# A change to a kernel

A Trainium2 kernel in Tile. Each change is traced through the code before it is run; then its result is given, and at the end why.

## The reference

~~~python
import jax, jax.numpy as jnp
from jax import lax
import numpy as np
D_MODEL = 2048
BATCH = 1
SEQ = 256
DEPTH = 2
DEC_BATCH = 8
DEC_SEQ = 4
PAST_LEN = 2048
PAGE_SIZE = 128
N_META = 16
D_A = D_MODEL // 2
D_B = D_MODEL // 2
K_A = 31
K_B = 3
D_IN_EVEN = 2 * D_A + 3 * D_B
POOL_WINDOWS = (2, 4, 8, 16)
N_POOL_GROUPS = 4
D_POOL = D_MODEL // N_POOL_GROUPS
POOL_BUF = 15
D_FF = 4 * D_MODEL
N_EVEN = (DEPTH + 1) // 2
N_ODD = DEPTH // 2
EPS = 1e-6
kernel_name = "hybrid_conv_pool_decoder_step"
def rmsnorm(x, g):
    xf = x.astype(jnp.float32)
    y = xf * lax.rsqrt(jnp.mean(xf * xf, axis=-1, keepdims=True) + EPS)
    return (y * g.astype(jnp.float32)).astype(x.dtype)
def layernorm(x, g, b):
    xf = x.astype(jnp.float32)
    mu = jnp.mean(xf, axis=-1, keepdims=True)
    xc = xf - mu
    y = xc * lax.rsqrt(jnp.mean(xc * xc, axis=-1, keepdims=True) + EPS)
    return (y * g.astype(jnp.float32) + b.astype(jnp.float32)).astype(x.dtype)
def causal_dwconv(x_ext, w):
    c = x_ext.shape[-1]
    return lax.conv_general_dilated(
        x_ext, w[:, None, :].astype(x_ext.dtype), window_strides=(1,), padding='VALID',
        dimension_numbers=('NWC', 'WIO', 'NWC'), feature_group_count=c)
def even_mixer(h, buf_a, buf_b, w_in, conv_a_w, conv_a_b, ln_g, ln_b, conv_b_w, w_out):
    proj = jnp.einsum('nld,de->nle', h, w_in)
    a_val, a_gate, b_gate, c_gate, b_x = jnp.split(
        proj, [D_A, 2 * D_A, 2 * D_A + D_B, 2 * D_A + 2 * D_B], axis=-1)
    a = a_val * jax.nn.sigmoid(a_gate)
    a_ext = jnp.concatenate([buf_a, a], axis=1)
    a_conv = causal_dwconv(a_ext, conv_a_w) + conv_a_b.astype(a.dtype)
    a_out = jax.nn.silu(layernorm(a_conv, ln_g, ln_b))
    v = c_gate * b_x
    v_ext = jnp.concatenate([buf_b, v], axis=1)
    b_out = b_gate * causal_dwconv(v_ext, conv_b_w)
    y = jnp.einsum('nle,ed->nld', jnp.concatenate([a_out, b_out], axis=-1), w_out)
    return y, a_ext[:, -(K_A - 1):], v_ext[:, -(K_B - 1):]
def pool_mixer(h, buf, pos, w_groups, scale):
    l = h.shape[1]
    u_ext = jnp.concatenate([buf, h], axis=1)
    cs = jnp.cumsum(u_ext.astype(jnp.float32), axis=1)
    cs = jnp.pad(cs, ((0, 0), (1, 0), (0, 0)))
    end = cs[:, POOL_BUF + 1:]
    hf = h.astype(jnp.float32)
    outs = []
    for g, w in enumerate(POOL_WINDOWS):
        sl = slice(g * D_POOL, (g + 1) * D_POOL)
        start = cs[:, POOL_BUF + 1 - w:POOL_BUF + 1 - w + l, sl]
        cnt = jnp.minimum(pos + 1, w).astype(jnp.float32)[None, :, None]
        pooled = (end[..., sl] - start) / cnt - hf[..., sl]
        outs.append(jnp.einsum('nlc,cd->nld', pooled, w_groups[g].astype(jnp.float32)))
    y = jnp.concatenate(outs, axis=-1) * scale.astype(jnp.float32)
    return y.astype(h.dtype), u_ext[:, -POOL_BUF:]
def squared_relu_mlp(h, w_up, w_down):
    return jnp.einsum('nlf,fd->nld', jnp.square(jax.nn.relu(jnp.einsum('nld,df->nlf', h, w_up))), w_down)
def trunk(x, pos, bufs_a, bufs_b, bufs_p, norm_mix, norm_mlp, norm_final, w_in_even,
          conv_a_w, conv_a_b, ln_a_g, ln_a_b, conv_b_w, w_out_even, pool_w, pool_scale,
          w_mlp_up, w_mlp_down):
    new_a, new_b, new_p = [], [], []
    for layer in range(DEPTH):
        h = rmsnorm(x, norm_mix[layer])
        if layer % 2 == 0:
            e = layer // 2
            y, na, nb = even_mixer(h, bufs_a[e], bufs_b[e], w_in_even[e], conv_a_w[e], conv_a_b[e],
                                   ln_a_g[e], ln_a_b[e], conv_b_w[e], w_out_even[e])
            new_a.append(na)
            new_b.append(nb)
        else:
            o = layer // 2
            y, npool = pool_mixer(h, bufs_p[o], pos, pool_w[o], pool_scale[o])
            new_p.append(npool)
        x = x + y
        x = x + squared_relu_mlp(rmsnorm(x, norm_mlp[layer]), w_mlp_up[layer], w_mlp_down[layer])
    x = rmsnorm(x, norm_final)
    return x, jnp.stack(new_a), jnp.stack(new_b), jnp.stack(new_p)
def setup_inputs(seed: int = 0) -> dict:
    key = jax.random.key(seed)
    ks = jax.random.split(key, 20)
    def nrm(k, shape, scale):
        return jax.random.normal(k, shape, jnp.float32) * scale
    return {
        "x_prompt": nrm(ks[0], (BATCH, SEQ, D_MODEL), 1.0),
        "x_sample": nrm(ks[1], (DEC_BATCH, DEC_SEQ, D_MODEL), 1.0),
        "state_conv_a": nrm(ks[2], (N_EVEN, DEC_BATCH, K_A - 1, D_A), 0.5),
        "state_conv_b": nrm(ks[3], (N_EVEN, DEC_BATCH, K_B - 1, D_B), 0.5),
        "state_pool": nrm(ks[4], (N_ODD, DEC_BATCH, POOL_BUF, D_MODEL), 1.0),
        "meta_tokens": nrm(ks[5], (N_META, D_MODEL), 1.0),
        "norm_mix": 1.0 + nrm(ks[6], (DEPTH, D_MODEL), 0.02),
        "norm_mlp": 1.0 + nrm(ks[7], (DEPTH, D_MODEL), 0.02),
        "norm_final": 1.0 + nrm(ks[8], (D_MODEL,), 0.02),
        "w_in_even": nrm(ks[9], (N_EVEN, D_MODEL, D_IN_EVEN), D_MODEL ** -0.5),
        "conv_a_w": nrm(ks[10], (N_EVEN, K_A, D_A), K_A ** -0.5),
        "conv_a_b": nrm(ks[11], (N_EVEN, D_A), 0.02),
        "ln_a_g": 1.0 + nrm(ks[12], (N_EVEN, D_A), 0.02),
        "ln_a_b": nrm(ks[13], (N_EVEN, D_A), 0.02),
        "conv_b_w": nrm(ks[14], (N_EVEN, K_B, D_B), K_B ** -0.5),
        "w_out_even": nrm(ks[15], (N_EVEN, D_A + D_B, D_MODEL), (D_A + D_B) ** -0.5),
        "pool_w": nrm(ks[16], (N_ODD, N_POOL_GROUPS, D_POOL, D_POOL), D_POOL ** -0.5),
        "pool_scale": 1.0 + nrm(ks[17], (N_ODD, D_MODEL), 0.02),
        "w_mlp_up": nrm(ks[18], (DEPTH, D_MODEL, D_FF), D_MODEL ** -0.5),
        "w_mlp_down": nrm(ks[19], (DEPTH, D_FF, D_MODEL), D_FF ** -0.5),
    }
def reference(x_prompt, x_sample, state_conv_a, state_conv_b, state_pool, meta_tokens,
              norm_mix, norm_mlp, norm_final, w_in_even, conv_a_w, conv_a_b, ln_a_g, ln_a_b,
              conv_b_w, w_out_even, pool_w, pool_scale, w_mlp_up, w_mlp_down):
    params = (norm_mix, norm_mlp, norm_final, w_in_even, conv_a_w, conv_a_b, ln_a_g, ln_a_b,
              conv_b_w, w_out_even, pool_w, pool_scale, w_mlp_up, w_mlp_down)
    dt = x_prompt.dtype
    meta = jnp.broadcast_to(meta_tokens.astype(dt)[None], (BATCH, N_META, D_MODEL))
    xp = jnp.concatenate([meta, x_prompt], axis=1)
    pos_p = jnp.arange(N_META + SEQ, dtype=jnp.int32)
    zeros_a = [jnp.zeros((BATCH, K_A - 1, D_A), dt) for _ in range(N_EVEN)]
    zeros_b = [jnp.zeros((BATCH, K_B - 1, D_B), dt) for _ in range(N_EVEN)]
    zeros_p = [jnp.zeros((BATCH, POOL_BUF, D_MODEL), dt) for _ in range(N_ODD)]
    yp, new_conv_a_prompt, new_conv_b_prompt, new_pool_prompt = trunk(
        xp, pos_p, zeros_a, zeros_b, zeros_p, *params)
    y_prompt = yp[:, N_META:]
    pos_s = PAST_LEN + jnp.arange(DEC_SEQ, dtype=jnp.int32)
    bufs_a = [state_conv_a[e] for e in range(N_EVEN)]
    bufs_b = [state_conv_b[e] for e in range(N_EVEN)]
    bufs_p = [state_pool[o] for o in range(N_ODD)]
    y_sample, new_conv_a_sample, new_conv_b_sample, new_pool_sample = trunk(
        x_sample, pos_s, bufs_a, bufs_b, bufs_p, *params)
    return (y_prompt, y_sample, new_conv_a_prompt, new_conv_b_prompt, new_pool_prompt,
            new_conv_a_sample, new_conv_b_sample, new_pool_sample)
_drawn_inputs = setup_inputs
def setup_inputs(seed=0):
    import zlib
    import numpy as np
    out = dict(_drawn_inputs(seed))
    spreads = {}
    factors = {'norm_mlp': 2.711,
     'norm_final': 2.865,
     'conv_a_b': 3.691,
     'ln_a_g': 6.508,
     'ln_a_b': 7.031,
     'pool_scale': 6.081}
    for name, (base, spread) in spreads.items():
        noise = np.random.default_rng([zlib.crc32(name.encode()), seed]).standard_normal(out[name].shape)
        drawn = base * np.exp(spread * noise) if base else spread * noise
        out[name] = __import__('jax').numpy.asarray(drawn.astype(out[name].dtype))
    for name, factor in factors.items():
        out[name] = (out[name] * factor).astype(out[name].dtype)
    return out
~~~

## The kernel

This version passes the check below.

~~~python
from contextlib import ExitStack
import numpy as np
import concourse.bacc as bacc
import concourse.bass as bass
import concourse.tile as tile
from concourse import mybir
from concourse.bass_utils import run_bass_kernel_spmd
from concourse.masks import make_identity
F32 = mybir.dt.float32
F32R = mybir.dt.float32r
AF = mybir.ActivationFunctionType
ALU = mybir.AluOpType
P = 128
D = 2048
NK = D // P
DFF = 4 * D
NMETA, SEQ, NB, NS = 16, 256, 8, 4
TP = NMETA + SEQ
T = TP + NB * NS
TE = T + NB * NS
T1 = T - NMETA
KA, KB = 31, 3
EA = KA - 1 + NS
EB = KB - 1 + NS
XA = KA - 1 + TP
XB = KB - 1 + TP
NI = 8
PB = 15
EP = PB + NS
NBLK = 4
CT, HT, WB = 16, 8, 5
WARM = 9
ST_AT, NI_AT = 24, (52, 60)
LN_AT = (56, 84, 92)
NM_AT = ((60, 66), (96, 104))
NP_AT = (12, 16)
EPS = 1e-6
def grouped(ks, ms, first):
    ks, ms = list(ks), list(ms)
    order = [(k, m) for k in ks for m in ms[:first]]
    return order + [(k, m) for m in ms[first:] for k in ks]
def in_proj_columns():
    a = [[i, NI + i] for i in range(NI)]
    b = [[2 * NI + i, 3 * NI + i, 4 * NI + i] for i in range(NI)]
    order = a[0] + a[1]
    for i in range(NI):
        order += (a[i + 2] if i + 2 < NI else []) + b[i]
    return order
IN_ORDER = grouped(range(NK), in_proj_columns(), 4)
OUT_B_ORDER = grouped(range(NI, NK), range(NK), 6)
OUT_A_ORDER = grouped(range(NI), range(NK), 6)
OUT_ORDER = OUT_B_ORDER + OUT_A_ORDER
GROUPS = (3, 2, 1, 0)
POOL_ORDER = [
    (g, k, m) for g in GROUPS for k, m in grouped(range(4), range(4), 4 if g == GROUPS[0] else 0)
]
CHANNELS = [tuple(range(NK)), [4 * g + k for g in GROUPS for k in range(4)]]
def up_order(layer, j):
    return grouped(CHANNELS[layer], range(j * CT, (j + 1) * CT), UP_FIRST[layer] if j == 0 else 0)
def down_order(layer, j):
    return grouped(range(j * CT, (j + 1) * CT), CHANNELS[1 - layer], 4)
UP_FIRST = (4, 7)
UP_ORDER, DOWN_ORDER = (
    [[x for j in range(NBLK) for x in order(layer, j)] for layer in range(2)]
    for order in (up_order, down_order)
)
C_NMIX, C_NMLP, C_NFIN = 0, 2 * NK, 4 * NK
C_CAB = 5 * NK
C_LNG, C_LNB = C_CAB + NI, C_CAB + 2 * NI
C_PSC = C_LNB + NI
C_CBW = C_PSC + NK
C_CAW = C_CBW + NI * KB
NPAR = C_CAW + NI * KA
def view(ap, dims, offset=0):
    return bass.AP(ap.tensor, ap.offset + offset, [list(ap.ap[0])] + dims)
def trunk(
    tc, xT, par, sa, sb, sp, w_in, w_out, w_pool, w_up, w_down, o_y, o_cap, o_cas, o_cbp, o_cbs,
    o_pold, o_pnew,
):
    nc = tc.nc
    act, dve, pe = nc.scalar, nc.vector, nc.tensor
    ctx = ExitStack()
    const = ctx.enter_context(tc.tile_pool(name="const", bufs=1))
    wpool = ctx.enter_context(tc.tile_pool(name="wpool", bufs=2))
    tmp = ctx.enter_context(tc.tile_pool(name="tmp", bufs=2))
    psum = ctx.enter_context(tc.tile_pool(name="psum", bufs=8, space=bass.MemoryType.PSUM))
    def bank(name):
        return psum.tile([P, 512], F32, tag="mm", name=name)
    pt = const.tile([P, NPAR], F32, name="pt")
    x = const.tile([P, NK, T], F32, name="x")
    ident = const.tile([P, P], F32, name="ident")
    ones = const.tile([P, P], F32, name="ones")
    inv_d = const.tile([P, 1], F32, name="inv_d")
    inv_a = const.tile([P, P], F32, name="inv_a")
    r = [const.tile([P, T], F32, name=f"r{i}") for i in range(2)]
    def halves(pool, name, n):
        return [
            tuple(pool.tile([P, n], F32R, name=f"{name}{p}{k}", bufs=1) for p in "hl")
            for k in range(8)
        ]
    S0, S1, S2 = halves(const, "s0", T), halves(const, "s1", TE), halves(const, "s2", T)
    X0 = S0 + S1
    YC = S0 + S2
    U = S0 + S2
    def pcol(c):
        return pt[:, c : c + 1]
    def split(hi, lo, v, pin=None):
        a = act.copy(hi, v)
        b = dve.tensor_tensor(out=lo, in0=v, in1=hi.bitcast(F32), op=ALU.subtract)
        if pin:
            pin(a)
            pin(b)
    chunks = []
    for w, n in ((w_in, len(IN_ORDER)), (w_out, len(OUT_ORDER))):
        chunks += [w[c] for c in range(n // CT)]
    for layer in range(2):
        if layer:
            chunks += [w_pool[c] for c in range(4)]
        for j in range(NBLK):
            for w in (w_up, w_down):
                chunks += [w[layer][c] for c in range(j * NK, (j + 1) * NK)]
    loaded, ready = [], {}
    LOADS = 4
    def load(upto, parts=(CT,)):
        while len(loaded) < min(upto, len(chunks)):
            c = len(loaded)
            wt = wpool.tile([P, CT * P], F32, tag="wt", name=f"wt{c}", bufs=3)
            loaded.append(wt)
            at = 0
            for n in parts:
                s = slice(at * P, (at + n) * P)
                nc.sync.dma_start(wt[:, s], chunks[c][:, s])
                at += n
                yield
    def run(steps):
        for _ in steps:
            pass
    def feed(upto, parts=(HT,), pin=None):
        while len(ready) < min(upto, len(chunks) * (CT // HT)):
            h = len(ready)
            c, part = divmod(h, CT // HT)
            wh = wpool.tile([P, HT * P], F32R, tag="wh", name=f"wh{h}", bufs=WB)
            wl = wpool.tile([P, HT * P], F32R, tag="wl", name=f"wl{h}", bufs=WB)
            at = 0
            for n in parts:
                s = slice(at * P, (at + n) * P)
                src = loaded[c][:, (part * HT + at) * P : (part * HT + at + n) * P]
                at += n
                with tc.high_priority(None if pin else 800):
                    split(wh[:, s], wl[:, s], src, pin)
                yield
            if part == CT // HT - 1:
                loaded[c] = None
            ready[h] = (wh, wl)
    tiles_done = [0]
    def product(order, moving, n, evac, n_k, hooks={}, hold=True):
        acc, seen, waiting = {}, {}, []
        last = max(hooks) if hooks and hold else 0
        for q, (k, m) in enumerate(order):
            t = tiles_done[0]
            tiles_done[0] += 1
            h, at = divmod(t, HT)
            if at == 0:
                run(load(t // CT + 1 + LOADS))
                run(feed(h + 1 + WB))
            if q in hooks:
                hooks[q]()
            if q >= last:
                for m2 in waiting:
                    evac(m2, acc.pop(m2)[:, :n])
                waiting.clear()
            if m not in acc:
                acc[m] = bank(f"mm{t}")
                seen[m] = 0
            wh, wl = (v[:, at * P : (at + 1) * P] for v in ready[h])
            xh, xl = moving(k)
            for i, (a, b) in enumerate(((wh, xh), (wh, xl), (wl, xh))):
                pe.matmul(
                    acc[m][:, :n],
                    a,
                    b,
                    start=seen[m] == 0 and i == 0,
                    stop=seen[m] == n_k - 1 and i == 2,
                )
            seen[m] += 1
            if seen[m] == n_k:
                if q < last:
                    waiting.append(m)
                else:
                    evac(m, acc.pop(m)[:, :n])
    def scale_x(m, cols, g0, dst, pin=None):
        xm = x[:, m, cols]
        n = xm.shape[-1]
        hi, lo = dst[m][0][:, :n], dst[m][1][:, :n]
        a = act.activation(hi, xm, AF.Copy, scale=pcol(g0 + m))
        b = dve.scalar_tensor_tensor(
            out=lo, in0=xm, scalar=pcol(g0 + m), in1=hi.bitcast(F32), op0=ALU.mult, op1=ALU.subtract
        )
        if pin:
            pin(a)
            pin(b)
        return (a if pin else b).ins
    def square(v, s2, first, by=dve):
        n = v.shape[-1]
        if first:
            act.activation(s2[:, :n], v, AF.Square)
        else:
            sq = tmp.tile([P, T], F32, tag="sq", name="sq")[:, :n]
            act.activation(sq, v, AF.Square)
            by.tensor_tensor(out=s2[:, :n], in0=s2[:, :n], in1=sq, op=ALU.add)
    def new_sum():
        return tmp.tile([P, T], F32, tag="ssum", name="ssum")
    def rsqrt_mean(sums, n, inv, name):
        q = n // 4
        mean = bank(f"{name}_mean")
        for i, v in enumerate(sums):
            for c in range(4):
                pe.matmul(
                    mean[:q, c : c + 1], v[:, c * q : (c + 1) * q], inv[:, :1],
                    start=i == 0 and c == 0, stop=i == len(sums) - 1 and c == 3,
                )
        w = [tmp.tile([P, 4], F32, tag=f"n{i}", name=f"{name}{i}")[:q, :] for i in range(3)]
        diag = tmp.tile([P, T], F32, tag="diag", name=f"{name}_diag", bufs=1)[:q, :n]
        with tc.high_priority():
            v, s, e = w
            dve.tensor_scalar(out=v, in0=mean[:q, :4], scalar1=EPS, scalar2=None, op0=ALU.add)
            act.activation(s, v, AF.Sqrt)
            dve.reciprocal(s, s)
            dve.tensor_tensor(out=e, in0=s, in1=s, op=ALU.mult)
            dve.scalar_tensor_tensor(
                out=e, in0=e, scalar=-0.5, in1=v, op0=ALU.mult, op1=ALU.mult
            )
            dve.scalar_tensor_tensor(out=s, in0=e, scalar=1.5, in1=s, op0=ALU.add, op1=ALU.mult)
            dve.tensor_tensor(
                out=diag.rearrange("p (c t) -> p c t", c=4),
                in0=view(ident[:q, :], [[0, 4], [1, q]]),
                in1=view(s, [[1, 4], [0, q]]),
                op=ALU.mult,
            )
        def spread():
            out = bank(f"{name}_r")[:, :n]
            pe.matmul(out, ones[:q, :], diag, start=True, stop=True)
            return out
        return spread
    def norm_hooks(at, stat, use):
        kept = []
        return {at[0]: lambda: kept.append(stat()), at[1]: lambda: use(kept[0]())}
    act.dma_start(x[:, 0, :], xT[:, 0, :])
    act.dma_start(pt[:, :NK], par[:, :NK])
    first = load(1, (2, 2, 4, 4, 4))
    next(first)
    next(first)
    for k in range(1, 4):
        nc.sync.dma_start(x[:, k, :], xT[:, k, :])
        next(first)
    run(first)
    nc.gpsimd.memset(ones, 1.0)
    tc.keep_in_program_order(act.activation(r[1][:, :1], ones[:, :1], AF.Copy, scale=ones[:, :1]))
    for c in range(1, 4):
        first = load(1 + c, (8, 8))
        for k in (4 * c, 4 * c + 2):
            nc.sync.dma_start(x[:, k : k + 2, :], xT[:, k : k + 2, :])
            next(first)
        run(first)
    warm = bank("warm")
    for i in range(WARM):
        pe.matmul(warm[:, :P], ones, ones, start=True, stop=True)
    nc.gpsimd.memset(inv_d, 1.0 / D)
    nc.gpsimd.memset(inv_a, 1.0 / (NI * P))
    make_identity(nc, ident)
    allc = slice(0, T)
    s2 = new_sum()
    pin = tc.keep_in_program_order
    with tc.high_priority():
        for m in range(2 * WB):
            ins = scale_x(m, allc, C_NMIX, X0, pin)
            if m == 3:
                begun = ins
            if m % 2 == 0:
                first = feed(m // 2 + 1, (4, 4) if m else (2, 2, 4), pin)
                next(first)
                if m == 0:
                    next(first)
            else:
                run(first)
    for m in range(2 * WB, NK):
        scale_x(m, allc, C_NMIX, X0)
    with tc.issue_after(begun):
        for m in range(NK):
            square(x[:, m, :], s2, m == 0, nc.gpsimd)
    p0 = ExitStack()
    cp = p0.enter_context(tc.tile_pool(name="conv", bufs=2))
    rsq = cp.tile([P, T], F32, name="rsq", bufs=1)
    conv = [cp.tile([P, T], F32, name=f"conv{i}", bufs=1) for i in range(NI)]
    hs = cp.tile([P, NI, NB, EA], F32, name="hs", bufs=1)
    hv = cp.tile([P, NI, NB, EB], F32, name="hv", bufs=1)
    atail = cp.tile([P, NI, KA - 1], F32, name="atail", bufs=1)
    vtail = cp.tile([P, NI, KB - 1], F32, name="vtail", bufs=1)
    held = {}
    csum = []
    def batches(ap):
        return ap.rearrange("p (b e) -> p b e", b=NB)
    def kept_rows(i):
        wc = C_CAW + i * KA
        prod = cp.tile([P, NB * NS * (KA - 1)], F32, tag="prod", name=f"prod{i}", bufs=1)
        dve.tensor_tensor(
            out=prod.rearrange("p (b j k) -> p b j k", b=NB, j=NS),
            in0=view(hs[:, i, 0, :], [[EA, NB], [1, NS], [1, KA - 1]]),
            in1=view(pt[:, wc : wc + 1], [[0, NB], [0, NS], [1, KA - 1]]),
            op=ALU.mult,
        )
        dve.tensor_reduce(
            out=conv[i][:, TP:], in_=prod.rearrange("p (t k) -> p t k", k=KA - 1), op=ALU.add,
            axis=mybir.AxisListType.X,
        )
        act.activation(conv[i][:, TP:], conv[i][:, TP:], AF.Identity, bias=pcol(C_CAB + i))
    def mixer_a(i):
        vt, sg = held.pop(i), held.pop(NI + i)
        ext = cp.tile([P, XA], F32, tag="ext", name=f"ext{i}", bufs=3)
        nc.gpsimd.memset(ext[:, : KA - 1], 0.0)
        new = hs[:, i, :, KA - 1 :]
        with tc.high_priority():
            dve.tensor_tensor(out=ext[:, KA - 1 :], in0=vt[:, :TP], in1=sg[:, :TP], op=ALU.mult)
            dve.tensor_tensor(
                out=new, in0=batches(vt[:, TP:]), in1=batches(sg[:, TP:]), op=ALU.mult
            )
        cv = conv[i]
        wc = C_CAW + i * KA
        act.activation(
            cv[:, :TP], ext[:, :TP], AF.Identity, scale=pcol(wc), bias=pcol(C_CAB + i)
        )
        act.copy(atail[:, i, :], ext[:, TP:])
        cs = batches(cv[:, TP:])
        for d in range(NS):
            dve.scalar_tensor_tensor(
                out=cs[:, :, d:], in0=new[:, :, : NS - d], scalar=pcol(wc + KA - 1 - d),
                in1=cs[:, :, d:], op0=ALU.mult, op1=ALU.add,
            )
        for k in range(1, KA):
            lo = KA - 1 - k
            dve.scalar_tensor_tensor(
                out=cv[:, lo:TP], in0=ext[:, k + lo : k + TP], scalar=pcol(wc + k),
                in1=cv[:, lo:TP], op0=ALU.mult, op1=ALU.add,
            )
        if i == 0:
            csum.append(new_sum())
            act.copy(csum[0], cv)
        else:
            dve.tensor_tensor(out=csum[0], in0=csum[0], in1=cv, op=ALU.add)
    def mixer_b(i, ps):
        bt, c2 = held.pop(2 * NI + i), held.pop(3 * NI + i)
        ext = cp.tile([P, XB], F32, tag="vext", name=f"vext{i}")
        nc.gpsimd.memset(ext[:, : KB - 1], 0.0)
        es = hv[:, i]
        with tc.high_priority():
            dve.tensor_tensor(out=ext[:, KB - 1 :], in0=ps[:, :TP], in1=c2[:, :TP], op=ALU.mult)
            dve.tensor_tensor(
                out=es[:, :, KB - 1 :], in0=batches(ps[:, TP:]), in1=batches(c2[:, TP:]),
                op=ALU.mult,
            )
        act.copy(vtail[:, i, :], ext[:, TP:])
        cv = cp.tile([P, T], F32, tag="vconv", name=f"vconv{i}")
        cs = batches(cv[:, TP:])
        wc = C_CBW + i * KB
        act.activation(cv[:, :TP], ext[:, :TP], AF.Copy, scale=pcol(wc))
        act.activation(cs, es[:, :, :NS], AF.Copy, scale=pcol(wc))
        for k in range(1, KB):
            for o, e in ((cv[:, :TP], ext[:, k : k + TP]), (cs, es[:, :, k : k + NS])):
                dve.scalar_tensor_tensor(
                    out=o, in0=e, scalar=pcol(wc + k), in1=o, op0=ALU.mult, op1=ALU.add
                )
        dve.tensor_tensor(out=cv, in0=cv, in1=bt, op=ALU.mult)
        split(YC[NI + i][0], YC[NI + i][1], cv)
    def evac_in(m, ps):
        kind, i = divmod(m, NI)
        if kind == 4:
            mixer_b(i, ps)
            return
        t = cp.tile([P, T], F32, tag=f"in{kind}", name=f"in{m}")
        by = rsq if kind == 3 else r[0]
        with tc.high_priority():
            dve.tensor_tensor(out=t, in0=ps, in1=by, op=ALU.mult)
            if kind == 1:
                act.activation(t, t, AF.Sigmoid)
        held[m] = t
        if kind == 1:
            mixer_a(i)
    def norm_in(rn):
        with tc.high_priority():
            act.copy(r[0], rn)
            ins = dve.tensor_tensor(out=rsq, in0=r[0], in1=r[0], op=ALU.mult)
        with tc.issue_after(ins.ins):
            for i in range(NI):
                kept_rows(i)
    def states():
        nc.sync.dma_start(pt[:, NK:], par[:, NK:])
        nc.sync.dma_start(hs, sa)
        nc.sync.dma_start(hv, sb)
    product(
        IN_ORDER, lambda k: [v[:, :T] for v in X0[k]], T, evac_in, NK,
        {ST_AT: states,
         **norm_hooks(NI_AT, lambda: rsqrt_mean([s2], T, inv_d, "ni"), norm_in)},
    )
    vs = new_sum()
    def center():
        nc.gpsimd.dma_start(o_cap, atail)
        nc.gpsimd.dma_start(o_cas, hs)
        nc.gpsimd.dma_start(o_cbp, vtail)
        nc.gpsimd.dma_start(o_cbs, hv)
        mean = bank("mean_a")[:, :T]
        pe.matmul(mean, inv_a, csum[0], start=True, stop=True)
        for i in range(NI):
            dve.tensor_tensor(out=conv[i], in0=conv[i], in1=mean, op=ALU.subtract)
            square(conv[i], vs, i == 0)
    def layernorm(rn):
        rl = cp.tile([P, T], F32, tag="rl", name="rl", bufs=1)
        act.copy(rl, rn)
        for i in range(NI):
            dve.tensor_tensor(out=conv[i], in0=conv[i], in1=rl, op=ALU.mult)
            z = cp.tile([P, T], F32, tag="in0", name=f"z{i}")
            sg = cp.tile([P, T], F32, tag="in1", name=f"sg{i}")
            gb = dict(scale=pcol(C_LNG + i), bias=pcol(C_LNB + i))
            act.activation(sg, conv[i], AF.Sigmoid, **gb)
            act.activation(z, conv[i], AF.Identity, **gb)
            dve.tensor_tensor(out=z, in0=z, in1=sg, op=ALU.mult)
            split(YC[i][0], YC[i][1], z)
    def add_x(m, ps, cols=allc):
        dve.tensor_tensor(out=x[:, m, cols], in0=x[:, m, cols], in1=ps, op=ALU.add)
    product(
        OUT_B_ORDER, lambda k: YC[k], T, add_x, NI,
        {LN_AT[0]: center,
         **norm_hooks(LN_AT[1:], lambda: rsqrt_mean([vs], T, inv_a, "nl"), layernorm)}, False,
    )
    p0.close()
    p1 = ctx.enter_context(tc.tile_pool(name="mlp", bufs=2))
    X1 = S1 + halves(p1, "s3", TE)
    part = p1.tile([P, NK, NB * NS], F32, name="part", bufs=1)
    htail = p1.tile([P, NK, PB + NB * NS], F32, name="htail", bufs=1)
    s2 = new_sum()
    def evac_out(m, ps):
        add_x(m, ps)
        scale_x(m, allc, C_NMLP, X1)
        square(x[:, m, :], s2, m == 0)
    product(OUT_A_ORDER, lambda k: YC[k], T, evac_out, NI)
    def mlp(layer, cols, s2, rt, last, extra=None):
        n = cols.stop - cols.start
        def evac_up(m, ps):
            a = p1.tile([P, T], F32, tag="a", name=f"a{m}")[:, :n]
            u = p1.tile([P, T], F32, tag="u", name=f"u{m}")[:, :n]
            dve.scalar_tensor_tensor(
                out=a, in0=ps, scalar=0.0, in1=rt[:, :n], op0=ALU.max, op1=ALU.mult
            )
            act.activation(u, a, AF.Square)
            split(*(v[:, :n] for v in U[m % CT]), u)
        def norm(rn):
            act.copy(rt[:, :n], rn)
        for j in range(NBLK):
            product(
                up_order(layer, j), lambda k: [v[:, :n] for v in X1[k]], n, evac_up, NK,
                norm_hooks(
                    NM_AT[layer], lambda: rsqrt_mean([s2], n, inv_d, f"nm{layer}"), norm
                )
                if j == 0
                else {},
            )
            if j == 0 and extra:
                extra()
            def evac_down(m, ps, j=j):
                add_x(m, ps, cols)
                if j == NBLK - 1:
                    last(m)
            product(
                down_order(layer, j), lambda k: [v[:, :n] for v in U[k % CT]], n, evac_down, CT
            )
    def pool_state():
        with tc.tile_pool(name="kept", bufs=1) as kp:
            kept = kp.tile([P, NK, NB * PB], F32, name="kept")
            nc.sync.dma_start(kept, sp)
            nc.gpsimd.dma_start(o_pold, kept)
            nc.gpsimd.memset(part, 0.0)
            for g in range(4):
                w = 2 << g
                for j in range(min(NS, w - 1)):
                    lo = max(0, PB + j - w + 1)
                    dve.tensor_reduce(
                        out=view(part[:, 4 * g, :], [[NS, 4 * NB]], j),
                        in_=view(kept[:, 4 * g, :], [[PB, 4 * NB], [1, PB - lo]], lo),
                        op=ALU.add, axis=mybir.AxisListType.X,
                    )
            for k in range(NK):
                split(X1[k][0][:, T:], X1[k][1][:, T:], part[:, k, :])
    s2b = new_sum()
    def last_0(m):
        scale_x(m, allc, C_NMIX + NK, X1)
        square(x[:, m, :], s2b, m == CHANNELS[1][0])
    mlp(0, allc, s2, r[1], last_0, pool_state)
    tail = slice(T - NB * NS - PB, T)
    live = slice(NMETA, T)
    p2 = ExitStack()
    pp = p2.enter_context(tc.tile_pool(name="win", bufs=2))
    def norm_pool(rn):
        act.copy(r[0], rn)
        act.copy(htail, x[:, :, tail])
    def new_rows():
        nt = PB + NB * NS
        dve.tensor_tensor(
            out=htail, in0=htail, in1=view(r[0][:, tail], [[0, NK], [1, nt]]), op=ALU.mult
        )
        dve.tensor_tensor(
            out=htail, in0=htail,
            in1=view(pt[:, C_NMIX + NK : C_NMIX + 2 * NK], [[1, NK], [0, nt]]), op=ALU.mult,
        )
        nc.gpsimd.dma_start(o_pnew, htail)
    s2c = new_sum()
    zs, scaled = {}, {}
    def evac_pool(gm, ps):
        g, m = gm
        if m == 0:
            zs[g] = pp.tile([P, 4, TE], F32, tag="z", name=f"z{g}")
        act.activation(zs[g][:, m, :], ps, AF.Copy, scale=pcol(C_PSC + 4 * g + m))
        if m == 3:
            pool_group(g, zs.pop(g))
    def pool_group(g, z):
        w = 2 << g
        four = slice(4 * g, 4 * g + 4)
        zt = z[:, :, :T]
        dve.tensor_tensor(out=zt, in0=zt, in1=view(r[0], [[0, 4], [1, T]]), op=ALU.mult)
        dve.tensor_tensor(
            out=x[:, four, live], in0=x[:, four, live], in1=z[:, :, live], op=ALU.subtract
        )
        src = z
        for step in range(g + 1):
            d = 1 << step
            dst = pp.tile([P, 4, T], F32, tag=f"win{step % 2}", name=f"win{g}_{step}", bufs=1)
            lo = NMETA if step == g else 2 * d - 1
            dve.tensor_tensor(
                out=dst[:, :, lo:TP], in0=src[:, :, lo:TP], in1=src[:, :, lo - d : TP - d],
                op=ALU.add,
            )
            src = dst
        dve.tensor_tensor(
            out=dst[:, :, TP:], in0=z[:, :, TP:T], in1=z[:, :, T:], op=ALU.add
        )
        for d in range(1, NS if g else 2):
            o = view(dst[:, 0, :], [[T, 4], [NS, NB], [1, NS - d]], TP + d)
            dve.tensor_tensor(
                out=o, in0=o, in1=view(z[:, 0, :], [[TE, 4], [NS, NB], [1, NS - d]], TP), op=ALU.add
            )
        for m in range(4 * g, 4 * g + 4):
            dve.scalar_tensor_tensor(
                out=x[:, m, live], in0=dst[:, m % 4, live], scalar=1.0 / w, in1=x[:, m, live],
                op0=ALU.mult, op1=ALU.add,
            )
            scaled[m] = scale_x(m, live, C_NMLP + NK, X1)
            square(x[:, m, live], s2c, m == CHANNELS[1][0])
    product(
        [(4 * g + k, (g, m)) for g, k, m in POOL_ORDER], lambda k: X1[k], TE, evac_pool, 4,
        norm_hooks(NP_AT, lambda: rsqrt_mean([s2b], T, inv_d, "np"), norm_pool),
    )
    s2d = [new_sum(), new_sum()]
    def rows_out():
        with tc.issue_after(scaled[CHANNELS[1][-1]]):
            new_rows()
    def last_1(m):
        end = m == NK - 1
        square(x[:, m, live], s2d[end], end or m == 0)
    mlp(1, live, s2c, r[1], last_1, rows_out)
    p2.close()
    rf = rsqrt_mean([v[:, :T1] for v in s2d], T1, inv_d, "nf")()
    op = ctx.enter_context(tc.tile_pool(name="outp", bufs=1))
    at = 0
    for q, n in enumerate((1, 1) + (2,) * 7):
        y = op.tile([P, n, T1], F32, name=f"y{q}")
        for k in range(n):
            dve.scalar_tensor_tensor(
                out=y[:, k, :], in0=x[:, at + k, live], scalar=pcol(C_NFIN + at + k), in1=rf,
                op0=ALU.mult, op1=ALU.mult,
            )
        (nc.sync if q % 2 else nc.scalar).dma_start(o_y[:, at : at + n, :], y)
        at += n
    ctx.close()
def tiles_in_order(w, order):
    kt, mt = w.shape[0] // P, w.shape[1] // P
    t = w.reshape(kt, P, mt, P)
    ks, ms = np.array([k for k, _ in order]), np.array([m for _, m in order])
    t = t.transpose(0, 2, 1, 3)[ks, ms]
    return np.ascontiguousarray(
        t.reshape(-1, CT, P, P).transpose(0, 2, 1, 3)
    ).reshape(-1, P, CT * P)
def channels(a):
    a = np.moveaxis(np.asarray(a), -1, 0)
    return np.moveaxis(a.reshape(-1, P, *a.shape[1:]), 1, 0)
_OUTS = [
    ("o_y", (P, NK, T1)),
    ("o_cap", (P, NI, KA - 1)),
    ("o_cas", (P, NI, NB, EA)),
    ("o_cbp", (P, NI, KB - 1)),
    ("o_cbs", (P, NI, NB, EB)),
    ("o_pold", (P, NK, NB * PB)),
    ("o_pnew", (P, NK, PB + NB * NS)),
]
def kernel(
    x_prompt, x_sample, state_conv_a, state_conv_b, state_pool, meta_tokens, norm_mix, norm_mlp,
    norm_final, w_in_even, conv_a_w, conv_a_b, ln_a_g, ln_a_b, conv_b_w, w_out_even, pool_w,
    pool_scale, w_mlp_up, w_mlp_down,
):
    xs = np.concatenate([meta_tokens, x_prompt[0], x_sample.reshape(NB * NS, D)], axis=0)
    xT = channels(xs)
    par = np.concatenate(
        [
            *(channels(a) for a in (*norm_mix, *norm_mlp, norm_final)),
            *(channels(a[0]) for a in (conv_a_b, ln_a_g, ln_a_b, pool_scale)),
            channels(conv_b_w[0]).reshape(P, NI * KB),
            channels(conv_a_w[0]).reshape(P, NI * KA),
        ],
        axis=1,
    )
    pad = lambda a: np.pad(a, ((0, 0), (0, NS), (0, 0)))
    sa = channels(pad(state_conv_a[0]))
    sb = channels(pad(state_conv_b[0]))
    sp = channels(state_pool[0]).reshape(P, NK, NB * PB)
    w_pool = np.concatenate(
        [
            tiles_in_order(pool_w[0, g], [(k, m) for q, k, m in POOL_ORDER if q == g])
            for g in GROUPS
        ]
    )
    arrays = {
        "xT": xT,
        "par": par,
        "sa": sa,
        "sb": sb,
        "sp": sp,
        "w_in": tiles_in_order(w_in_even[0], IN_ORDER),
        "w_out": tiles_in_order(w_out_even[0], OUT_ORDER),
        "w_pool": w_pool,
        "w_up": np.stack([tiles_in_order(w, o) for w, o in zip(w_mlp_up, UP_ORDER)]),
        "w_down": np.stack([tiles_in_order(w, o) for w, o in zip(w_mlp_down, DOWN_ORDER)]),
    }
    arrays = {k: np.ascontiguousarray(v) for k, v in arrays.items()}
    nc = bacc.Bacc("TRN2", target_bir_lowering=False, num_devices=1)
    args = {
        k: nc.dram_tensor(k, v.shape, mybir.dt.from_np(v.dtype), kind="ExternalInput").ap()
        for k, v in arrays.items()
    }
    for k, shape in _OUTS:
        args[k] = nc.dram_tensor(k, shape, F32, kind="ExternalOutput").ap()
    with tile.TileContext(nc) as tc:
        trunk(tc, **args)
    got = run_bass_kernel_spmd(nc, [arrays], core_ids=[0]).results[0]
    def rows(a):
        return np.ascontiguousarray(a.transpose(2, 1, 0)).reshape(a.shape[2], -1)
    y = rows(got["o_y"])
    y_prompt = y[:SEQ].reshape(1, SEQ, D)
    y_sample = y[SEQ:].reshape(NB, NS, D)
    new_ca_p = rows(got["o_cap"]).reshape(1, 1, KA - 1, -1)
    new_cb_p = rows(got["o_cbp"]).reshape(1, 1, KB - 1, -1)
    new_ca_s = rows(got["o_cas"].reshape(P, NI, -1)).reshape(1, NB, EA, -1)[:, :, NS:]
    new_cb_s = rows(got["o_cbs"].reshape(P, NI, -1)).reshape(1, NB, EB, -1)[:, :, NS:]
    kept = rows(got["o_pold"]).reshape(1, NB, PB, D)
    new = rows(got["o_pnew"])
    new_pp = new[:PB].reshape(1, 1, PB, D)
    new_ps = np.concatenate([kept[:, :, NS:], new[PB:].reshape(1, NB, NS, D)], axis=2)
    return y_prompt, y_sample, new_ca_p, new_cb_p, new_pp, new_ca_s, new_cb_s, new_ps
~~~

## The check

Each version is built for the chip and then run in the instruction-level simulator with its race detector on. The run must end, and the outputs must be finite and agree with the reference within bounds. A version can fail by a data race, a semaphore race, a deadlock, NaN or inf, wrong values, a read of memory that it has not written, or a refusal by the build. The simulator fills memory that was never written with NaN and refuses most reads of bytes that still belong to an earlier tile. Tile gives a tile its slot at its first write; tiles of one tag take their slots in the order in which the code first writes them, while other ready work may be reordered; a deadlock over slots is found when the kernel is built.

## Change 1, to the kernel above

~~~diff
--- before.py
+++ after.py
@@ -29,8 +29,8 @@
 EP = PB + NS
 NBLK = 4
 CT, HT, WB = 16, 8, 5
-WARM = 9
-ST_AT, NI_AT = 24, (52, 60)
+WARM = 7
+ST_AT, NI_AT = 48, (60, 68)
 LN_AT = (56, 84, 92)
 NM_AT = ((60, 66), (96, 104))
 NP_AT = (12, 16)
@@ -110,6 +110,17 @@
         if pin:
             pin(a)
             pin(b)
+    turn = []
+    def in_turn(dma):
+        if turn:
+            behind(dma, turn[-1], "in turn")
+        turn.append(dma.ins)
+    def behind(ins, other, why):
+        tc.add_manual_dep(
+            ins.ins, other.name,
+            mybir.DependencyInfo(mybir.DependencyClass.NoSync, mybir.DependencyReason.DATA),
+            reason=why,
+        )
     chunks = []
     for w, n in ((w_in, len(IN_ORDER)), (w_out, len(OUT_ORDER))):
         chunks += [w[c] for c in range(n // CT)]
@@ -129,7 +140,9 @@
             at = 0
             for n in parts:
                 s = slice(at * P, (at + n) * P)
-                nc.sync.dma_start(wt[:, s], chunks[c][:, s])
+                dma = (nc.sync if c or at else act).dma_start(wt[:, s], chunks[c][:, s])
+                if c or at:
+                    in_turn(dma)
                 at += n
                 yield
     def run(steps):
@@ -199,17 +212,25 @@
         if pin:
             pin(a)
             pin(b)
-        return (a if pin else b).ins
-    def square(v, s2, first, by=dve):
-        n = v.shape[-1]
+        return a if pin else b
+    def square(v, s2, first):
         if first:
-            act.activation(s2[:, :n], v, AF.Square)
+            act.activation(s2, v, AF.Square)
         else:
-            sq = tmp.tile([P, T], F32, tag="sq", name="sq")[:, :n]
+            sq = tmp.tile([P, 2, T], F32, tag="sq", name="sq")
+            sq = sq[:, : v.shape[1], : v.shape[2]] if len(v.shape) == 3 else sq[:, 0, : v.shape[1]]
             act.activation(sq, v, AF.Square)
-            by.tensor_tensor(out=s2[:, :n], in0=s2[:, :n], in1=sq, op=ALU.add)
+            return dve.tensor_tensor(out=s2, in0=s2, in1=sq, op=ALU.add)
     def new_sum():
-        return tmp.tile([P, T], F32, tag="ssum", name="ssum")
+        return tmp.tile([P, 2, T], F32, tag="ssum", name="ssum")
+    def fold(s2, n=T):
+        dve.tensor_tensor(out=s2[:, 0, :n], in0=s2[:, 0, :n], in1=s2[:, 1, :n], op=ALU.add)
+    def squares(m, cols, s2, first, last):
+        n = cols.stop - cols.start
+        ins = square(x[:, m - 1 : m + 1, cols], s2[:, :, :n], first)
+        if last:
+            fold(s2, n)
+        return ins
     def rsqrt_mean(sums, n, inv, name):
         q = n // 4
         mean = bank(f"{name}_mean")
@@ -245,23 +266,19 @@
     def norm_hooks(at, stat, use):
         kept = []
         return {at[0]: lambda: kept.append(stat()), at[1]: lambda: use(kept[0]())}
-    act.dma_start(x[:, 0, :], xT[:, 0, :])
     act.dma_start(pt[:, :NK], par[:, :NK])
-    first = load(1, (2, 2, 4, 4, 4))
-    next(first)
-    next(first)
-    for k in range(1, 4):
-        nc.sync.dma_start(x[:, k, :], xT[:, k, :])
+    first = None
+    for k in range(NK):
+        if k % 4 == 0:
+            first = load(1 + k // 4, (4, 4, 4, 4) if k else (2, 2, 4, 4, 4))
+        in_turn(nc.sync.dma_start(x[:, k, :], xT[:, k, :]))
         next(first)
-    run(first)
+        if k == 0:
+            next(first)
+        elif k % 4 == 3:
+            run(first)
     nc.gpsimd.memset(ones, 1.0)
     tc.keep_in_program_order(act.activation(r[1][:, :1], ones[:, :1], AF.Copy, scale=ones[:, :1]))
-    for c in range(1, 4):
-        first = load(1 + c, (8, 8))
-        for k in (4 * c, 4 * c + 2):
-            nc.sync.dma_start(x[:, k : k + 2, :], xT[:, k : k + 2, :])
-            next(first)
-        run(first)
     warm = bank("warm")
     for i in range(WARM):
         pe.matmul(warm[:, :P], ones, ones, start=True, stop=True)
@@ -275,7 +292,7 @@
         for m in range(2 * WB):
             ins = scale_x(m, allc, C_NMIX, X0, pin)
             if m == 3:
-                begun = ins
+                begun = ins.ins
             if m % 2 == 0:
                 first = feed(m // 2 + 1, (4, 4) if m else (2, 2, 4), pin)
                 next(first)
@@ -286,8 +303,8 @@
     for m in range(2 * WB, NK):
         scale_x(m, allc, C_NMIX, X0)
     with tc.issue_after(begun):
-        for m in range(NK):
-            square(x[:, m, :], s2, m == 0, nc.gpsimd)
+        for m in range(1, NK, 2):
+            squares(m, allc, s2, m == 1, m == NK - 1)
     p0 = ExitStack()
     cp = p0.enter_context(tc.tile_pool(name="conv", bufs=2))
     rsq = cp.tile([P, T], F32, name="rsq", bufs=1)
@@ -343,7 +360,7 @@
                 in1=cv[:, lo:TP], op0=ALU.mult, op1=ALU.add,
             )
         if i == 0:
-            csum.append(new_sum())
+            csum.append(new_sum()[:, 0])
             act.copy(csum[0], cv)
         else:
             dve.tensor_tensor(out=csum[0], in0=csum[0], in1=cv, op=ALU.add)
@@ -393,15 +410,15 @@
             for i in range(NI):
                 kept_rows(i)
     def states():
-        nc.sync.dma_start(pt[:, NK:], par[:, NK:])
-        nc.sync.dma_start(hs, sa)
-        nc.sync.dma_start(hv, sb)
+        in_turn(nc.sync.dma_start(pt[:, NK:], par[:, NK:]))
+        in_turn(nc.sync.dma_start(hs, sa))
+        in_turn(nc.sync.dma_start(hv, sb))
     product(
         IN_ORDER, lambda k: [v[:, :T] for v in X0[k]], T, evac_in, NK,
         {ST_AT: states,
-         **norm_hooks(NI_AT, lambda: rsqrt_mean([s2], T, inv_d, "ni"), norm_in)},
+         **norm_hooks(NI_AT, lambda: rsqrt_mean([s2[:, 0]], T, inv_d, "ni"), norm_in)},
     )
-    vs = new_sum()
+    vs = new_sum()[:, 0]
     def center():
         nc.gpsimd.dma_start(o_cap, atail)
         nc.gpsimd.dma_start(o_cas, hs)
@@ -434,19 +451,21 @@
     p0.close()
     p1 = ctx.enter_context(tc.tile_pool(name="mlp", bufs=2))
     X1 = S1 + halves(p1, "s3", TE)
-    part = p1.tile([P, NK, NB * NS], F32, name="part", bufs=1)
     htail = p1.tile([P, NK, PB + NB * NS], F32, name="htail", bufs=1)
     s2 = new_sum()
     def evac_out(m, ps):
         add_x(m, ps)
         scale_x(m, allc, C_NMLP, X1)
-        square(x[:, m, :], s2, m == 0)
+        if m % 2:
+            squares(m, allc, s2, m == 1, m == NK - 1)
     product(OUT_A_ORDER, lambda k: YC[k], T, evac_out, NI)
     def mlp(layer, cols, s2, rt, last, extra=None):
         n = cols.stop - cols.start
+        held = ExitStack()
+        ap = held.enter_context(tc.tile_pool(name=f"act{layer}", bufs=2))
         def evac_up(m, ps):
-            a = p1.tile([P, T], F32, tag="a", name=f"a{m}")[:, :n]
-            u = p1.tile([P, T], F32, tag="u", name=f"u{m}")[:, :n]
+            a = ap.tile([P, T], F32, tag="a", name=f"a{m}")[:, :n]
+            u = ap.tile([P, T], F32, tag="u", name=f"u{m}")[:, :n]
             dve.scalar_tensor_tensor(
                 out=a, in0=ps, scalar=0.0, in1=rt[:, :n], op0=ALU.max, op1=ALU.mult
             )
@@ -458,7 +477,7 @@
             product(
                 up_order(layer, j), lambda k: [v[:, :n] for v in X1[k]], n, evac_up, NK,
                 norm_hooks(
-                    NM_AT[layer], lambda: rsqrt_mean([s2], n, inv_d, f"nm{layer}"), norm
+                    NM_AT[layer], lambda: rsqrt_mean([s2[:, 0, :n]], n, inv_d, f"nm{layer}"), norm
                 )
                 if j == 0
                 else {},
@@ -466,15 +485,21 @@
             if j == 0 and extra:
                 extra()
             def evac_down(m, ps, j=j):
-                add_x(m, ps, cols)
+                if layer and j == NBLK - 1 and m == NK - 1:
+                    for h in halves_1:
+                        add_x(m, ps[:, h.start - NMETA : h.stop - NMETA], h)
+                else:
+                    add_x(m, ps, cols)
                 if j == NBLK - 1:
                     last(m)
             product(
                 down_order(layer, j), lambda k: [v[:, :n] for v in U[k % CT]], n, evac_down, CT
             )
+        held.close()
     def pool_state():
         with tc.tile_pool(name="kept", bufs=1) as kp:
             kept = kp.tile([P, NK, NB * PB], F32, name="kept")
+            part = kp.tile([P, NK, NB * NS], F32, name="part")
             nc.sync.dma_start(kept, sp)
             nc.gpsimd.dma_start(o_pold, kept)
             nc.gpsimd.memset(part, 0.0)
@@ -492,10 +517,12 @@
     s2b = new_sum()
     def last_0(m):
         scale_x(m, allc, C_NMIX + NK, X1)
-        square(x[:, m, :], s2b, m == CHANNELS[1][0])
+        if m % 2:
+            squares(m, allc, s2b, m == CHANNELS[1][1], m == CHANNELS[1][-1])
     mlp(0, allc, s2, r[1], last_0, pool_state)
     tail = slice(T - NB * NS - PB, T)
     live = slice(NMETA, T)
+    halves_1 = slice(NMETA, NMETA + T1 // 2), slice(NMETA + T1 // 2, T)
     p2 = ExitStack()
     pp = p2.enter_context(tc.tile_pool(name="win", bufs=2))
     def norm_pool(rn):
@@ -512,11 +539,16 @@
         )
         nc.gpsimd.dma_start(o_pnew, htail)
     s2c = new_sum()
-    zs, scaled = {}, {}
+    zs, scaled, queue = {}, {}, []
+    def queued(ins):
+        if queue:
+            behind(ins, queue[-1], "groups in order")
+        queue.append(ins.ins)
+        return ins
     def evac_pool(gm, ps):
         g, m = gm
         if m == 0:
-            zs[g] = pp.tile([P, 4, TE], F32, tag="z", name=f"z{g}")
+            zs[g] = pp.tile([P, 4, TE], F32, tag="z", name=f"z{g}", bufs=3)
         act.activation(zs[g][:, m, :], ps, AF.Copy, scale=pcol(C_PSC + 4 * g + m))
         if m == 3:
             pool_group(g, zs.pop(g))
@@ -524,59 +556,77 @@
         w = 2 << g
         four = slice(4 * g, 4 * g + 4)
         zt = z[:, :, :T]
-        dve.tensor_tensor(out=zt, in0=zt, in1=view(r[0], [[0, 4], [1, T]]), op=ALU.mult)
-        dve.tensor_tensor(
-            out=x[:, four, live], in0=x[:, four, live], in1=z[:, :, live], op=ALU.subtract
-        )
+        queued(dve.tensor_tensor(out=zt, in0=zt, in1=view(r[0], [[0, 4], [1, T]]), op=ALU.mult))
         src = z
         for step in range(g + 1):
             d = 1 << step
             dst = pp.tile([P, 4, T], F32, tag=f"win{step % 2}", name=f"win{g}_{step}", bufs=1)
             lo = NMETA if step == g else 2 * d - 1
-            dve.tensor_tensor(
+            queued(dve.tensor_tensor(
                 out=dst[:, :, lo:TP], in0=src[:, :, lo:TP], in1=src[:, :, lo - d : TP - d],
                 op=ALU.add,
-            )
+            ))
             src = dst
-        dve.tensor_tensor(
+        queued(dve.tensor_tensor(
             out=dst[:, :, TP:], in0=z[:, :, TP:T], in1=z[:, :, T:], op=ALU.add
-        )
+        ))
         for d in range(1, NS if g else 2):
             o = view(dst[:, 0, :], [[T, 4], [NS, NB], [1, NS - d]], TP + d)
-            dve.tensor_tensor(
+            queued(dve.tensor_tensor(
                 out=o, in0=o, in1=view(z[:, 0, :], [[TE, 4], [NS, NB], [1, NS - d]], TP), op=ALU.add
-            )
+            ))
+        queued(dve.tensor_tensor(
+            out=x[:, four, live], in0=x[:, four, live], in1=z[:, :, live], op=ALU.subtract
+        ))
+        for m in (0, 2):
+            xm = x[:, 4 * g + m : 4 * g + m + 2, live]
+            queued(dve.scalar_tensor_tensor(
+                out=xm, in0=dst[:, m : m + 2, live], scalar=1.0 / w, in1=xm,
+                op0=ALU.mult, op1=ALU.add,
+            ))
         for m in range(4 * g, 4 * g + 4):
-            dve.scalar_tensor_tensor(
-                out=x[:, m, live], in0=dst[:, m % 4, live], scalar=1.0 / w, in1=x[:, m, live],
-                op0=ALU.mult, op1=ALU.add,
-            )
-            scaled[m] = scale_x(m, live, C_NMLP + NK, X1)
-            square(x[:, m, live], s2c, m == CHANNELS[1][0])
+            ins = scale_x(m, live, C_NMLP + NK, X1)
+            scaled[m] = ins.ins
+            queued(ins)
     product(
         [(4 * g + k, (g, m)) for g, k, m in POOL_ORDER], lambda k: X1[k], TE, evac_pool, 4,
-        norm_hooks(NP_AT, lambda: rsqrt_mean([s2b], T, inv_d, "np"), norm_pool),
+        norm_hooks(NP_AT, lambda: rsqrt_mean([s2b[:, 0]], T, inv_d, "np"), norm_pool),
     )
+    p2.close()
+    squared = []
+    for m in CHANNELS[1][1::2]:
+        ins = squares(m, live, s2c, not squared, m == CHANNELS[1][-1])
+        if ins:
+            behind(ins, queue[-1], "first the operands")
+        squared.append(m)
     s2d = [new_sum(), new_sum()]
     def rows_out():
         with tc.issue_after(scaled[CHANNELS[1][-1]]):
             new_rows()
     def last_1(m):
-        end = m == NK - 1
-        square(x[:, m, live], s2d[end], end or m == 0)
+        if m == NK - 1:
+            for h in halves_1:
+                square(x[:, m, h], s2d[1][:, 0, h.start - NMETA : h.stop - NMETA], True)
+        elif m == NK - 2:
+            square(x[:, m, live], s2d[0][:, 0, :T1], False)
+        elif m % 2:
+            squares(m, live, s2d[0], m == 1, m == NK - 3)
+        for m in (m - 1, m) if m % 2 else ():
+            act.activation(x[:, m, live], x[:, m, live], AF.Copy, scale=pcol(C_NFIN + m))
     mlp(1, live, s2c, r[1], last_1, rows_out)
-    p2.close()
-    rf = rsqrt_mean([v[:, :T1] for v in s2d], T1, inv_d, "nf")()
+    spread = rsqrt_mean([v[:, 0, :T1] for v in s2d], T1, inv_d, "nf")
+    idle = bank("idle")
+    for i in range(6):
+        pin(pe.matmul(idle[:, :P], ones, ones, start=True, stop=True))
+    rf = spread()
     op = ctx.enter_context(tc.tile_pool(name="outp", bufs=1))
     at = 0
-    for q, n in enumerate((1, 1) + (2,) * 7):
+    for q, n in enumerate((1,) * 4 + (2,) * 6):
         y = op.tile([P, n, T1], F32, name=f"y{q}")
-        for k in range(n):
-            dve.scalar_tensor_tensor(
-                out=y[:, k, :], in0=x[:, at + k, live], scalar=pcol(C_NFIN + at + k), in1=rf,
-                op0=ALU.mult, op1=ALU.mult,
-            )
-        (nc.sync if q % 2 else nc.scalar).dma_start(o_y[:, at : at + n, :], y)
+        dve.tensor_tensor(
+            out=y, in0=x[:, at : at + n, live], in1=view(rf, [[0, n], [1, T1]]), op=ALU.mult
+        )
+        (nc.scalar if q % 2 else nc.sync).dma_start(o_y[:, at : at + n, :], y)
         at += n
     ctx.close()
 def tiles_in_order(w, order):
~~~

### Trace

1. Hunks in order.
 - `WARM` 9→7, `ST_AT` 24→48, `NI_AT` (52,60)→(60,68).
 - New `in_turn` and `behind`: NoSync edges between instructions.
 - `load`: the first piece of chunk 0 moves to the ACT queue; the other loads are chained.
 - `scale_x` returns the instruction object. `square`, `new_sum`, `fold` and `squares` use `[P, 2, T]` for tags `sq` and `ssum`.
 - The opening DMAs form one loop over 16 channels.
 - Opening squares go in pairs, with DVE adds in place of GpSimd. `csum` and `vs` take row 0.
 - `part` moves to pool `kept`; tags `a` and `u` move to a per-layer pool.
 - Pool groups: DVE chain, `z` with 3 slots, subtraction moved, squares after the product, `p2` closed earlier.
 - The tail: halves for channel 15, in-place final gain, six idle matmuls, multiplication by `rf` from PSUM.

2. Opening loop. At k=0 `load(1, (2,2,4,4,4))` is advanced twice, giving pieces 0 (ACT) and 1. At k=1, 2, 3 pieces 2, 3, 4 follow, and `run(first)` ends it. At k=4 `load(2, (4,4,4,4))` gives one piece per k to k=7. k=12..15 does chunk 3. All 16 channels and all columns of four chunks are written.

3. Does the chain deadlock? `wt` has `bufs=3`, so chunk 3 needs chunk 0's slot, and x13 to x15 now stand behind chunk 3's pieces. Chunk 0 is released after halves 0 and 1 are split. Pinned order is scale 0, half 0 in part, scale 1, rest, scale 2, half 1, scale 3. That needs x0..x3 and chunk 0 only. The pinned loop ends at m=9 and half 4, in chunk 2. x13 is first needed by the unpinned scales. No cycle.

4. `states` at q=48: by then `load(3+1+4)` has issued chunk 7, which waits on halves 8 and 9, thus on matmuls of halves 3 and 4 (tiles 24..39). Those matmuls need no `pt[:, NK:]`, `hs` or `hv`. At q=60 four accumulators, the warm bank's slot and the mean are live or recycled; q=64 opens a fifth accumulator and q=68 takes the spread bank. That is eight at most.

5. Sums. `squares(1, ...)` writes both rows of `s2[:, :, :n]` by `act.activation(s2, v, AF.Square)`; m=3..15 add a two-row `sq`; at m=15 `fold` puts the total in row 0, which `s2[:, 0]` hands to the mean. Evacuation in the output product runs 0,1,..15, so each odd m finds channel m-1 already added. In layer 0's down product the order is 12,13,14,15,8,..,3: first at 13, last at 3, matching `CHANNELS[1][1]` and `[-1]`. `square(conv[i], vs, ...)` takes the two-dimensional branch with `sq[:, 0, :304]`. Row 1 of `csum`, `vs` and `s2d[1]` is never written; is it read? Every use indexes row 0 or the `[:, 0]` slice, so no NaN comes from it.

6. Space, since two tags grew. Constants: pt 1568, x 19456, ident, ones and inv_a 1536, inv_d 32, r 2432, S0 19456, S1 21504, S2 19456: 85440. wpool: 24576 + 40960 = 65536. tmp: sq 4864, ssum 4864, small 192, diag 1216: 11136. Together 162112.
 - Conv phase: rsq 1216, conv 9728, hs 8704, hv 1536, atail 960, vtail 64, prod 3840, ext 3648, vext 2208, vconv 2432, in0..in3 9728, rl 1216: 45280, total 207392.
 - Pool phase: S3 21504, htail 3008, z 3·5376 = 16128, win 9728: 50368, total 212480.
 - The Trainium skill's SBUF page gives 224 KiB less 16 KiB of scratch, 212992. Spare: a few hundred bytes. The moves of `part` (2048) and `a`/`u` (4864) out of this phase are what make it fit. Small builder constants are not printed, so some risk stays here.
 - The kept phase is 24512 + 4864 + 9728 on top of 162112, below that. Output: 24512 + 18432, also below.

7. Lifetime of `act0`: opened in `mlp`, then `kept` opens and closes inside `extra()`, then `held.close()`. Stack order holds. `part` is read by `split` inside the `with`, and Tile's release waits on those accesses. The local `held` shadows only inside `mlp`.

8. Pool chain. Every `queued` instruction is on DVE: `scale_x` without pin returns `b`. The chain follows code order, as do `win` slots, so single-slot `win0` and `win1` rotate without a cycle. Three groups of z can wait; the fourth gets its slot when group 3's last z reader, now the subtraction, finishes. That reader precedes its group's scales and depends on no later z. For g=3, step 3 has d=8, lo=16, reading from column 8, while step 2 wrote from lo=7: covered. The final x equals the old x minus z·r plus window/w; only the order of the subtraction moved. `xm` is `[P, 2, 288]`, and `dst[:, m:m+2, live]` matches.

9. Squares after the product: 13,15,9,11,5,7,1,3. The first returns None, so `if ins` skips the edge. Later adds wait on the last scale. `sq` has two slots, so the third Square waits for an add, which waits for a `lo` needing its ACT `hi`. Could ACT put the third Square in front of that `hi`? Tile grants the slot only on a release already scheduled, so the Square is not placed ahead. The mean at q=96 sits after these; seven accumulators plus one mean are eight banks, and none of the squares needs PE. `ssum` order stays s2, csum, vs, s2, s2b, s2c, s2d0, s2d1, each two behind a dead tile.

10. Tail. `halves_1` is (16,160) and (160,304), set before `mlp(1)`; layer 0 short-circuits on `layer`. PSUM slices are 0:144 and 144:288. In `last_1`, m=1 opens `s2d[0]`, m=13 folds, m=14 adds into row 0 after the fold, m=15 writes both halves of `s2d[1]`. All 16 channels are counted. The gain is applied at odd m to m-1 and m, after their squares; x14 is squared at m=14 and scaled at m=15. Tile tracks the write after read. No later reader wants unscaled x: `htail` was copied in the pool phase.

11. Output: `tensor_tensor` has x in SBUF and `view(rf, [[0, n], [1, T1]])` in PSUM. The Trainium skill's PSUM page allows one PSUM tensor input on VectorE. Shapes are n×288 throughout; 4 + 12 = 16 channels. The gain is applied once, by ACT. The idle matmuls write a bank that nobody reads, and `ones` is long written.

12. Manual edges point each instruction at an earlier one by name. The exact sense of `add_manual_dep` is not printed beyond a from/to pair, but `issue_after`-like use agrees with the later one waiting.

13. Weighing: no ordering, index or value fault was found. The most exposed place is the pool phase's space, with a few hundred bytes spare, a possible refusal; the riskiest access is the in-place final gain on x, closed by coming after `square` in `last_1`. The forecast is a pass.

Verdict before the run: it passes the check (chance of passing: 80 in 100).

### Result

The version passed the check.

## Why change 1 passed

A near version gave wrong values:

~~~text
output 0 (1, 256, 2048): relative error 5.077e-01 (under 2e-2 is asked for); farthest at (0, 236, 1787): 7.086614608764648 for 14.425827980041504
output 1 (8, 4, 2048): relative error 5.091e-01 (under 2e-2 is asked for); farthest at (7, 3, 1643): -5.939574241638184 for -12.370882034301758
output 2 (1, 1, 30, 1024): relative error 5.298e-07 (under 2e-2 is asked for); farthest at (0, 0, 6, 573): 1.2046436071395874 for 1.2046409845352173
output 3 (1, 1, 2, 1024): relative error 6.608e-07 (under 2e-2 is asked for); farthest at (0, 0, 1, 97): 4.162844181060791 for 4.162839889526367
[cut]
~~~

From that version to this one (the hunks that bear on the fault; 12 others are left out):

~~~diff
--- before.py
+++ after.py
@@ -610,9 +605,13 @@
             new_rows()
     def last_1(m):
-        if m >= NK - 2:
-            square(x[:, m, live], s2d[m == NK - 1][:, 0, :T1], m == NK - 1)
+        if m == NK - 1:
+            for h in halves_1:
+                square(x[:, m, h], s2d[1][:, 0, h.start - NMETA : h.stop - NMETA], True)
+        elif m == NK - 2:
+            square(x[:, m, live], s2d[0][:, 0, :T1], False)
         elif m % 2:
             squares(m, live, s2d[0], m == 1, m == NK - 3)
-        act.activation(x[:, m, live], x[:, m, live], AF.Copy, scale=pcol(C_NFIN + m))
+        for m in (m - 1, m) if m % 2 else ():
+            act.activation(x[:, m, live], x[:, m, live], AF.Copy, scale=pcol(C_NFIN + m))
     mlp(1, live, s2c, r[1], last_1, rows_out)
     spread = rsqrt_mean([v[:, 0, :T1] for v in s2d], T1, inv_d, "nf")
~~~

The easiest place to break is the final gain, now written in place over x while the last norm's sum of squares is still being collected. `squares` at an odd m reads `x[:, m - 1 : m + 1, cols]`, so channel m-1 must still be unscaled. The line `for m in (m - 1, m) if m % 2 else ():` scales both only after that square.

The near version ran `act.activation(x[:, m, live], x[:, m, live], AF.Copy, scale=pcol(C_NFIN + m))` at every m. Channels 0, 2, ..., 12, seven of them, were scaled before being squared; 14 and 15 were squared on their own first. With `'norm_final': 2.865`, 2.865² is about 8.21, so the mean grows by about (9 + 7·8.21)/16 = 4.15 and the result shrinks to about 0.491 of its value. The message gives 7.0866/14.4258 = 0.491 and a relative error of 0.5077. Outputs 2 and 3, which come from before the last norm, agree; the rest is cut. No order is missing: Tile keeps the traced read after the traced write, so the value is wrong by program order. The rule comes from the code.

The trace in hindsight. The forecast was right. Step 10 decided it: the gain goes "to m-1 and m, after their squares". Step 13 names that access.

Step 6 is false in one number: "vext 2208". XB is 274, so a row is 1096 bytes, 1120 padded to 32, and two slots take 2240; the conv phase is 45312 and the total 207424, still under 212992. The pool phase's 212480 recounts.

Two orders in the trace are slightly off, without harm. In step 3 the second piece of half 1 is split after scale 3, because `run(first)` follows `scale_x` at m=3. In step 9 it is the fourth Square, not the third, that waits for an add: the first writes `s2c` directly and takes no `sq` slot.

Step 9's "Tile grants the slot only on a release already scheduled" and step 12's sense of `add_manual_dep` were guesses. The pass settles that the build finds room and no deadlock; chip timing is not run.

To carry over. When a change scales a buffer in place while a reduction over its unscaled values is still being collected, and the reduction now goes in pairs, check for every index that its square is issued before its scaling.
